# A change to a kernel

A Trainium2 kernel in raw Bass. Each change is traced through the code before it is run; then its result is given, and at the end why.

## The inputs

From the reference program:

~~~python
D_MODEL = 1024
BATCH = 1
SEQ = 512
DEPTH = 1
DEC_BATCH = 1
DEC_SEQ = 512
PAST_LEN = 128
GRID_W = 64
ROPE_THETA = 10000.0
Q_BLOCK = 128
RMS_EPS = 1e-6
GQA_HEADS = 8
GQA_KV_HEADS = 2
GQA_HEAD_DIM = 64
MLA_HEADS = 8
MLA_Q_LORA = 256
MLA_KV_LORA = 128
MLA_NOPE = 64
MLA_ROPE = 32
MLA_V = 64
D_GQA_OUT = GQA_HEADS * GQA_HEAD_DIM
D_MLA_OUT = MLA_HEADS * MLA_V
D_MIX = D_GQA_OUT + D_MLA_OUT
IN_SPLITS = (
    GQA_HEADS * GQA_HEAD_DIM,
    GQA_KV_HEADS * GQA_HEAD_DIM,
    GQA_KV_HEADS * GQA_HEAD_DIM,
    MLA_Q_LORA,
    MLA_KV_LORA,
    MLA_ROPE,
)
D_IN = sum(IN_SPLITS)
N_EXPERTS = 16
CAPACITY_FACTOR = 2
D_FF_EXPERT = 1024
kernel_name = "hybrid_gqa_mla_ec_moe_encoder"
_drawn_inputs = setup_inputs
def setup_inputs(seed: int = 0) -> dict:
    key = jax.random.key(seed)
    ks = jax.random.split(key, 24)
    f32 = jnp.float32
    def nrm(k, shape, fan_in):
        return jax.random.normal(k, shape, f32) * (fan_in ** -0.5)
    def gain(k, n):
        return 1.0 + 0.02 * jax.random.normal(k, (n,), f32)
    return {
        'x_prompt': jax.random.normal(ks[0], (BATCH, SEQ, D_MODEL), f32),
        'x_sample': jax.random.normal(ks[1], (DEC_BATCH, DEC_SEQ, D_MODEL), f32),
        'norm_attn': gain(ks[2], D_MODEL),
        'w_in': nrm(ks[3], (D_MODEL, D_IN), D_MODEL),
        'gqa_q_norm': gain(ks[4], GQA_HEAD_DIM),
        'gqa_k_norm': gain(ks[5], GQA_HEAD_DIM),
        'mla_q_a_norm': gain(ks[6], MLA_Q_LORA),
        'mla_w_uq': nrm(ks[7], (MLA_Q_LORA, MLA_HEADS * (MLA_NOPE + MLA_ROPE)), MLA_Q_LORA),
        'mla_q_nope_norm': gain(ks[8], MLA_NOPE),
        'mla_q_pe_norm': gain(ks[9], MLA_ROPE),
        'mla_kv_a_norm': gain(ks[10], MLA_KV_LORA),
        'mla_w_ukv': nrm(ks[11], (MLA_KV_LORA, MLA_HEADS * (MLA_NOPE + MLA_V)), MLA_KV_LORA),
        'mla_k_nope_norm': gain(ks[12], MLA_NOPE),
        'mla_k_pe_norm': gain(ks[13], MLA_ROPE),
        'out_norm_a': gain(ks[14], D_GQA_OUT),
        'out_norm_b': gain(ks[15], D_MLA_OUT),
        'w_o': nrm(ks[16], (D_MIX, D_MODEL), D_MIX),
        'norm_ffn': gain(ks[17], D_MODEL),
        'w_router': nrm(ks[18], (D_MODEL, N_EXPERTS), D_MODEL),
        'w_gate': nrm(ks[19], (N_EXPERTS, D_MODEL, D_FF_EXPERT), D_MODEL),
        'w_up': nrm(ks[20], (N_EXPERTS, D_MODEL, D_FF_EXPERT), D_MODEL),
        'w_down': nrm(ks[21], (N_EXPERTS, D_FF_EXPERT, D_MODEL), D_FF_EXPERT),
    }
def setup_inputs(seed=0):
    import zlib
    import numpy as np
    out = dict(_drawn_inputs(seed))
    spreads = {}
    factors = {'gqa_q_norm': 4.338,
     'gqa_k_norm': 3.893,
     'mla_q_a_norm': 3.763,
     'mla_q_nope_norm': 4.543,
     'mla_q_pe_norm': 6.606,
     'mla_k_nope_norm': 4.623,
     'mla_k_pe_norm': 7.026,
     'out_norm_a': 4.165,
     'out_norm_b': 4.308,
     'norm_ffn': 4.272}
    for name, (base, spread) in spreads.items():
        noise = np.random.default_rng([zlib.crc32(name.encode()), seed]).standard_normal(out[name].shape)
        drawn = base * np.exp(spread * noise) if base else spread * noise
        out[name] = __import__('jax').numpy.asarray(drawn.astype(out[name].dtype))
    for name, factor in factors.items():
        out[name] = (out[name] * factor).astype(out[name].dtype)
    return out
~~~

## The kernel

This version passes the check below. Parts that the changes do not touch are left out, as marked.

~~~python
from contextlib import ExitStack
import numpy as np
import concourse.bass as bass
from concourse import mybir
F32 = mybir.dt.float32
F32R = mybir.dt.float32r
U32 = mybir.dt.uint32
ALU = mybir.AluOpType
ACT = mybir.ActivationFunctionType
AX = mybir.AxisListType
P = 128
BANK = 512
EPS = 1e-6
SETS, SEQ, D = 2, 512, 1024
GRID_W, ROPE_THETA = 64, 10000.0
TS = SEQ // P
T = SETS * TS
KD = D // P
QH, KVH, HD = 8, 2, 64
MH, Q_LORA, KV_LORA, NOPE, PE_D, VD = 8, 256, 128, 64, 32, 64
QK = NOPE + PE_D
C_K = QH * HD
C_V = C_K + KVH * HD
C_CQ = C_V + KVH * HD
C_CKV = C_CQ + Q_LORA
C_KPE = C_CKV + KV_LORA
# ... lines 27 to 33 stand in the diff
EXPERTS, FF = 16, 1024
CAP = 2 * SEQ // EXPERTS
PAIRED = 32 + EXPERTS
CHUNK = 2 * D
RING = 6
# ... lines 39 to 45 stand in the diff
def rotary_tables():
    out = []
    for rot in (HD, PE_D):
        half = rot // 2
        inv = (ROPE_THETA ** (-np.arange(0, half, 2, dtype=np.float32) / half)).astype(np.float32)
        row = np.repeat(np.arange(SEQ // GRID_W, dtype=np.float32), GRID_W)
        col = np.tile(np.arange(GRID_W, dtype=np.float32), SEQ // GRID_W)
# ... lines 53 to 60 left out
class Phase:
# ... lines 62 to 65 left out
    def sem(self, name):
        self.sems.append(self.nc.alloc_semaphore(f"{name}_{self.suffix}"))
        return self.sems[-1]
# ... lines 69 to 72 left out
class Steps:
    def __init__(self, engine, sem):
        self.engine, self.sem, self.n = engine, sem, 0
    def did(self, instruction):
        instruction.then_inc(self.sem, 1)
        self.n += 1
    def wait(self):
        self.engine.wait_ge(self.sem, self.n)
def build(nc, a, out):
    x_dram = a["x"].rearrange("(t p) d -> t p d", p=P)
    out_rows = out.rearrange("(t p) d -> t p d", p=P)
    o_dram = nc.dram_tensor("attention_out", [T * P, D], F32).ap()
    o_rows = o_dram.rearrange("(t p) d -> t p d", p=P)
    h2_dram = nc.dram_tensor("h2", [T * P, D], F32).ap()
# ... lines 87 to 93 stand in the diff
        def banks(first, n):
            return ps[:, first:first + n, :].rearrange("p b c -> p (b c)")
        k = {}
        k["ident"] = sb("ident", [P, P])
        k["halves"] = sb("halves", [P, VD])
# ... lines 99 to 103 left out
        k["gcol"] = sb("gcol", [P, G_ROWS])
# ... lines 105 to 110 left out
        arena = shared_at + T * P * 4
        class Map:
            def __init__(self, at):
                self.at = at
            def __call__(self, name, shape, dt=F32):
                free = int(np.prod(shape[1:])) * 4
                t = nc.alloc_sbuf_tensor_at(name, shape, dt, offset=self.at)
                self.at += (free + 63) // 64 * 64
                return t
        sm = Map(shared_at)
        k["affT"] = sm("affT", [PAIRED, SEQ])
        k["places"] = sm("places", [PAIRED, 2, CAP])
        k["other"], k["best"], k["token"] = (sm(n, [PAIRED, CAP]) for n in ("other", "best", "token"))
        assert sm.at <= arena
# ... lines 125 to 132 stand in the diff
        ukv_raw = stage("ukv_raw", [P, UKV])
        assert stage.at <= temps_at
        tm = Map(temps_at)
        temps = {}
        temps["x"] = [tm(f"x{i}", [P, D]) for i in range(2)]
        hi_lo_at = tm.at
        tm.at += 2 * KD * P * 4
        sq_at = tm.at
        temps["sq"] = tm("sq", [P, D_IN])
        gains_at = tm.at
# ... lines 143 to 151 left out
        weights_at = temps_at + 33 * 1024 + 256
# ... lines 153 to 161 left out
        w["uqlo"] = wm("uqlo", [P, 2, UQ], F32R)
        w["ukvhi"] = wm("ukvhi", [P, UKV], F32R)
        w["ukvlo"] = wm("ukvlo", [P, UKV], F32R)
        end = nc.sbuf_usable_end // 64 * 64
        hl = Map(hi_lo_at)
        temps["xhi"] = [hl("xhi0", [P, KD, P], F32R), wm("xhi1", [P, KD, P], F32R)]
        temps["xlo"] = [hl("xlo0", [P, KD, P], F32R), wm("xlo1", [P, KD, P], F32R)]
        assert wm.at <= end and tm.at <= weights_at
# ... lines 170 to 182 stand in the diff
        att["rsum"] = am("rsum", [P, 2, TS])
        assert am.at <= small_at
        att["p"] = [bm(f"prob{i}", [P, SEQ]) for i in range(3)]
        att["ptlo"] = [bm(f"probTlo{i}", [P, TS, 2 * P], F32R) for i in range(2)]
        att["pthi"] = [Map(shared_at)("probThi0", [P, TS, 2 * P], F32R), bm("probThi1", [P, TS, 2 * P], F32R)]
        att["v"] = [bm(f"v{i}", [P, TS, 2, VD], F32R) for i in range(2)]
        att["ot"] = bm("ot", [P, SEQ])
        att["otv"] = bm("otv", [VD, SEQ])
# ... lines 191 to 239 left out
        raw_loaded = [ctx.enter_context(nc.semaphore(f"raw_loaded{i}")) for i in range(RING)]
        o_stored = ctx.enter_context(nc.semaphore("o_stored"))
        wo_loaded = ctx.enter_context(nc.semaphore("wo_loaded"))
# ... lines 243 to 245 left out
def project(phase, a, x_dram, k, tp, w, att, pj, q_rows, kv_rows, w_raw, uq_raw, ukv_raw, ps, banks, pj_dram, q_dram, kv_dram):
# ... lines 247 to 259 left out
    sem = phase.sem
    rows_ready, mla_ready = sem("rows_ready"), sem("mla_ready")
    x_loaded = [sem("x_loaded0"), sem("x_loaded1")]
    gains_loaded, const_loaded, tables_loaded = sem("gains_loaded"), sem("const_loaded"), sem("tables_loaded")
    w_loaded, u_loaded = [sem(f"w_loaded{i}") for i in range(KD)], sem("u_loaded")
# ... lines 265 to 270 left out
        sem(n) for n in ("lat_done", "lat_squared", "proj_done", "row_copied", "row_squared"))
# ... lines 272 to 274 left out
    ukv_done, kv_done = sem("ukv_done"), sem("kv_done")
    stat_l, stat_a, stat_k, stat_b = sem("stat_l"), sem("stat_a"), sem("stat_k"), sem("stat_b")
    rl_done, ra_done, rk_done, rb_done = sem("rl_done"), sem("ra_done"), sem("rk_done"), sem("rb_done")
    pj_stored, mla_stored = [sem(f"pj_stored{i}") for i in range(TS)], [sem(f"mla_stored{i}") for i in range(TS)]
    pj_back, mla_back = sem("pj_back"), sem("mla_back")
    vsteps, psteps = sem("vector_steps"), sem("pool_steps")
    def sync_program(sp):
        def load_x(t):
            sp.dma_start(x[t % 2][:], x_dram[t]).then_inc(x_loaded[t % 2], 16)
        load_x(0)
        for i in range(KD):
            if i == KD // 2:
# ... lines 287 to 293 stand in the diff
            load_x(t)
            u = t - TS
            if u >= 0:
                sp.wait_ge(rows_ready, u + 1)
# ... lines 298 to 304 stand in the diff
        sp.wait_ge(lat_done, T)
        sp.dma_start(pjB[:, :, 0:C_CQ], pj_dram).then_inc(pj_back, 16)
        for u in range(TS):
# ... lines 308 to 314 stand in the diff
        def rotate(rows_ap, heads, rot, tab_ap, tmp):
            v = rows_ap.rearrange("p h (a b q) -> p h a b q", a=2, b=2)
            tv = tmp.rearrange("p (h a b q) -> p h a b q", h=heads, a=2, b=2)
            sin = tab_ap[:, 1, :].rearrange("p (a b q) -> p a b q", a=2, b=2)
            for b in range(2):
                for i in range(2):
                    steps.did(engine.tensor_tensor(tv[:, :, i, b, :], v[:, :, i, 1 - b, :],
                                                sin[:, i, b, :].unsqueeze(1).to_broadcast([P, heads, rot // 4]), ALU.mult))
# ... lines 323 to 326 left out
        def row_norms(t):
            qk = pj[:, t % TS, 0:C_V].rearrange("p (h c) -> p h c", h=heads)
            engine.wait_ge(ra_done, t + 1)
# ... lines 330 to 335 left out
        def rotate_queries(t):
            q = pj[:, t % TS, 0:C_K].rearrange("p (h c) -> p h c", h=QH)
            steps.did(rotate(q, QH, HD, k["gq"][:, t % TS], ra[:, 0:C_K]))
        def rotate_keys(t):
            keys = pj[:, t % TS, C_K:C_V].rearrange("p (h c) -> p h c", h=KVH)
            rotate(keys, KVH, HD, k["gk"][:, t % TS], ra[:, C_K:C_V]).then_inc(rows_ready, 1)
            steps.wait()
# ... lines 343 to 353 stand in the diff
            def queries():
                engine.wait_ge(rb_done, u + 1)
                steps.did(engine.tensor_tensor(q[:, :, 0:NOPE], q[:, :, 0:NOPE], broadcast(rsb[:, 0:MH], MH, NOPE), ALU.mult))
            def queries_pe():
                steps.did(engine.tensor_tensor(q[:, :, NOPE:QK], q[:, :, NOPE:QK], broadcast(rsb[:, MH:2 * MH], MH, PE_D), ALU.mult))
                steps.wait()
                rotate(q[:, :, NOPE:QK], MH, PE_D, k["gqp"][:, i], ra[:, 0:MH * PE_D]).then_inc(mla_ready, 1)
                engine.wait_ge(mla_ready, u + 1)
            return shared_keys, keys, queries, queries_pe
        return row_norms, rotate_keys_pe, rotate_queries, rotate_keys, mla_parts
    def gpsimd_program(pool):
        steps = Steps(pool, psteps)
        pool.memset(tp["grow"][:], 1.0).then_inc(rows_set, 1)
# ... lines 367 to 372 left out
        pool.tensor_tensor(k["halves"][:], k["ident"][:, 0:VD], k["ident"][:, VD:P], ALU.add).then_inc(halves_ready, 1)
# ... lines 374 to 376 left out
        at = 0
        for name, n in (("gqa_q_norm", HD), ("gqa_k_norm", HD), ("mla_q_pe_norm", PE_D), ("mla_k_pe_norm", PE_D)):
            pool.dma_start(tp["gb"][:, at:at + n], a[name].partition_broadcast(P)).then_inc(tables_loaded, 16)
            at += n
        pool.wait_ge(const_loaded, 16)
        def inverse_root(dst, src, scale, done):
            steps.did(pool.tensor_scalar(src, src, scale, EPS, ALU.mult, ALU.add))
            steps.wait()
            pool.tensor_tensor(dst, src, k["minus_half"][:, 0:src.shape[1]], ALU.pow).then_inc(done, 1)
# ... lines 386 to 420 left out
        return query_roots, key_roots, *row_pieces(pool, steps)
    def tensor_program(pe):
        pe.wait_ge(ident_ready, 1)
# ... lines 424 to 430 stand in the diff
            if t:
                pe.wait_ge(xlo_done, 2 * t)
            for b in range(2):
# ... lines 434 to 446 left out
        def queries(u):
            pe.wait_ge(clo_done, u + 1)
            if u:
                pe.wait_ge(kv_done, 3 * u)
            for n in range(2):
                dst = u_ps[:, n * BANK:n * BANK + half]
# ... lines 453 to 465 left out
        def chunk(t, c, group):
            name, lo, up, dst = group
# ... lines 468 to 527 left out
    def scalar_program(act):
        def load_gains():
            act.wait_ge(rows_set, 1)
            act.dma_start(tp["grow"][G_ATTN:G_ATTN + KD, :], a["norm_attn"].rearrange("(r c) -> r c", c=P)).then_inc(first_gain, 16)
            for row, name, n in ((G_QA, "mla_q_a_norm", Q_LORA), (G_KVA, "mla_kv_a_norm", KV_LORA), (G_OUT, "out_norm_a", C_K),
                                 (G_OUT + C_K // P, "out_norm_b", MH * VD), (G_FFN, "norm_ffn", D)):
# ... lines 534 to 539 stand in the diff
                act.wait_ge(w_loaded[i], 16)
                gain = k["gattn"][:, i:i + 1]
# ... lines 542 to 548 stand in the diff
                               scale=k["gcol"][:, G_QA + i:G_QA + i + 1]).then_inc(whi_done, 1)
            act.activation(w["ukvhi"][:], ukv_raw[:], ACT.Copy, scale=k["gcol"][:, G_KVA:G_KVA + 1]).then_inc(whi_done, 1)
        def x_high(t):
            act.wait_ge(x_loaded[t % 2], 16 * (t // 2 + 1))
            for b in range(2):
# ... lines 554 to 556 left out
                act.activation(xhi[t % 2][:, 4 * b:4 * b + 4, :], xt_ps[b].rearrange("p (a c) -> p a c", a=4),
                               ACT.Copy).then_inc(xhi_done, 1)
            if t:
                x_square(t)
        def x_square(t):
# ... lines 562 to 566 left out
            act.activation(sq[:, 0:D], x[t % 2][:], ACT.Square, accum_out=ssx[:, t:t + 1]).then_inc(ssx_done, 1)
        def latent_rows(t):
# ... lines 569 to 576 left out
            act.activation(pj[:, t % TS, C_CQ:D_IN], lat_ps, ACT.Copy, scale=rx[:, t:t + 1]).then_inc(lat_copied, 1)
            act.wait_ge(lat_copied, t + 1)
            act.activation(sq[:, C_CQ:D_IN], pj[:, t % TS, C_CQ:D_IN], ACT.Square).then_inc(lat_squared, 1)
        def latents_high(u):
# ... lines 581 to 583 left out
            act.activation(chi[:], c_ps.rearrange("p (a c) -> p a c", a=3), ACT.Copy).then_inc(chi_done, 1)
        def queries(u):
            act.wait_ge(uq_done, u + 1)
            if u >= TS:
                act.wait_ge(mla_stored[u - TS], 32)
            act.activation(q_rows[:, u % TS].rearrange("p (n h) c -> p n (h c)", n=2),
                           ps[:, 6:8, 0:half], ACT.Copy).then_inc(q_copied, 1)
# ... lines 591 to 593 left out
        def rows(t):
            act.wait_ge(proj_done, t + 1)
            act.wait_ge(ssx_done, min(t + 2, T))
            act.wait_ge(stat_a, t)
            act.activation(pj[:, t % TS, 0:C_CQ], row_ps, ACT.Copy, scale=rx[:, t:t + 1]).then_inc(row_copied, 1)
            act.wait_ge(row_copied, t + 1)
            act.activation(sq[:, 0:C_V], pj[:, t % TS, 0:C_V], ACT.Square).then_inc(row_squared, 1)
        def keys_values(u):
            act.wait_ge(ukv_done, u + 1)
            nope = u_ps.rearrange("p (h c) -> p h c", h=MH)[:, :, 0:NOPE]
            value = u_ps.rearrange("p (h c) -> p h c", h=MH)[:, :, NOPE:NOPE + VD]
# ... lines 605 to 612 stand in the diff
        x_high(0)
        split_weights()
        act.wait_ge(gt_ready, 1)
        act.activation(k["gcol"][:], ps[:, 5, 0:G_ROWS], ACT.Copy).then_inc(gcol_ready, 1)
# ... lines 617 to 638 left out
    def vector_program(dve):
        steps = Steps(dve, vsteps)
        row_norms, rotate_keys_pe, rotate_queries, rotate_keys, mla_parts = row_pieces(dve, steps)
        def split_weights():
            dve.wait_ge(first_ready, 1)
            for i in range(KD):
                gain = k["gattn"][:, i:i + 1]
                dve.wait_ge(whi_done, 2 * i + 1)
                dve.scalar_tensor_tensor(out=w["latlo"][:, i, :], in0=w_raw[:, i, C_CQ:D_IN], scalar=gain,
                                         in1=w["lathi"][:, i, :].bitcast(F32), op0=ALU.mult, op1=ALU.subtract).then_inc(wlo_done, 1)
                dve.wait_ge(whi_done, 2 * i + 2)
                dve.scalar_tensor_tensor(out=w["rowlo"][:, i, :], in0=w_raw[:, i, 0:C_CQ], scalar=gain,
                                         in1=w["rowhi"][:, i, :].bitcast(F32), op0=ALU.mult, op1=ALU.subtract).then_inc(wlo_done, 1)
        def split_up_weights():
            for i in range(2):
                dve.wait_ge(whi_done, 2 * KD + 1 + i)
                dve.scalar_tensor_tensor(out=w["uqlo"][:, i, :], in0=uq_raw[:, i, :], scalar=k["gcol"][:, G_QA + i:G_QA + i + 1],
                                         in1=w["uqhi"][:, i, :].bitcast(F32), op0=ALU.mult, op1=ALU.subtract).then_inc(wlo_done, 1)
            dve.wait_ge(whi_done, 2 * KD + 3)
            dve.scalar_tensor_tensor(out=w["ukvlo"][:], in0=ukv_raw[:], scalar=k["gcol"][:, G_KVA:G_KVA + 1],
                                     in1=w["ukvhi"][:].bitcast(F32), op0=ALU.mult, op1=ALU.subtract).then_inc(wlo_done, 1)
# ... lines 660 to 675 left out
        def scale_gain():
            dve.wait_ge(gcol_ready, 1)
            dve.tensor_scalar(k["gcol"][:, G_QN:G_QN + 1], k["gcol"][:, G_QN:G_QN + 1], float(QK) ** -0.5, None,
                              ALU.mult).then_inc(gcol_ready, 1)
        def x_low(t):
            for b in range(2):
                dve.wait_ge(xhi_done, 2 * t + b + 1)
                cols = slice(4 * b, 4 * b + 4)
                dve.tensor_tensor(xlo[t % 2][:, cols, :], xt_ps[b].rearrange("p (a c) -> p a c", a=4),
                                  xhi[t % 2][:, cols, :].bitcast(F32), ALU.subtract).then_inc(xlo_done, 1)
# ... lines 686 to 694 left out
        def latent_norms(t):
# ... lines 696 to 698 left out
            dve.tensor_scalar(row[:, C_CQ:C_CKV], row[:, C_CQ:C_CKV], rsl[:, 0:1], None, ALU.mult).then_inc(c_normed, 1)
# ... lines 700 to 707 left out
        def query_stats(u):
# ... lines 709 to 711 left out
            dve.tensor_reduce(ssb[:, MH:2 * MH], squares[:, :, NOPE:QK], AX.X, ALU.add).then_inc(stat_b, 1)
        def key_stats(u):
            dve.wait_ge(kv_done, 3 * u + 1)
            dve.tensor_reduce(ssk, sqk[:].rearrange("p (h c) -> p h c", h=MH), AX.X, ALU.add).then_inc(stat_k, 1)
# ... lines 716 to 764 left out
def attend(phase, project_signals, a, k, att, wo, ps, banks, o_rows, o_stored, wo_loaded):
    rows_ready, mla_ready, kv_done, proj_done, row_copied, pj_back, mla_back, xlo_done, clo_done, halves_ready = (
        project_signals[n] for n in ("rows_ready", "mla_ready", "kv_done", "proj_done", "row_copied", "pj_back", "mla_back",
                                     "xlo_done", "clo_done", "halves_ready"))
    STEPS = 8
    ALL = SETS * HEADS
    units = [(g, i) for g in range(ALL) for i in range(TS)]
# ... lines 772 to 788 stand in the diff
    sem = phase.sem
    prep_ready, prep_hi, prep_lo = sem("prep_ready"), sem("prep_hi"), sem("prep_lo")
# ... lines 791 to 807 stand in the diff
        elif g == QH:
            engine.wait_ge(mla_back, 32)
        elif g == HEADS:
            engine.wait_ge(rows_ready, T)
        elif g == HEADS + QH:
            engine.wait_ge(mla_ready, T)
    def pair_cols(u):
        return slice(u % 2 * P, (u % 2 + 1) * P)
    def sync_program(sp, route_first, route_second, route_rest):
        def store_heads(s, h0, h1):
            cols = slice(h0 * VD, h1 * VD)
            sp.wait_ge(o_done, HEADS * s + h1)
            sp.dma_start(o_rows[TS * s:TS * (s + 1), :, cols].rearrange("t p d -> p t d"),
                         att["rows"][s][0][:, :, cols]).then_inc(o_stored, 16)
# ... lines 822 to 835 left out
    def gpsimd_program(pool, query_roots, key_roots, row_norms, rotate_keys_pe, rotate_queries, rotate_keys, mla_parts):
# ... lines 837 to 849 left out
        def split_output_weights(pool, i):
            gain, raw = k["gcol"][:, G_OUT + i:G_OUT + i + 1], wo["raw"][:, i % 4, :]
            pool.wait_ge(wo_loaded, 16 * (KD // 2) if i >= KD - 4 else 16 * 2)
            pool.tensor_scalar(raw, raw, gain, None, ALU.mult).then_inc(wo_scaled, 1)
            pool.wait_ge(wo_scaled, i + 1)
            pool.tensor_copy(wo["hi"][:, i, :], raw).then_inc(wo_hi, 1)
            pool.wait_ge(wo_hi, i + 1)
# ... lines 857 to 862 stand in the diff
            wait_for_rows(pool, g)
            if n >= 2:
                pool.wait_ge(pv_done, TS // 2 * keys[n - 1])
            v = att["v"][n % 2]
            pool.tensor_copy(v[:, :, 0, :], value_of(g)).then_inc(vhi_done, 1)
            pool.wait_ge(vhi_done, n + 1)
# ... lines 869 to 878 stand in the diff
            if kind == "k":
                wait_for_rows(pe, g)
            if n:
                pe.wait_ge(prep_lo, n)
            for i in range(TS):
# ... lines 884 to 892 stand in the diff
            g, i = units[u]
            if i == 0:
                pe.wait_ge(prep_lo, prep_index["q", g] + 1)
            if u >= 3:
# ... lines 897 to 903 stand in the diff
            else:
                pe.matmul(dst, qhi[q][0:QK, cols], khi[kk][0:QK, :], start=True, stop=False)
                pe.matmul(dst, qhi[q][0:QK, cols], klo[kk][0:QK, :], start=False, stop=False)
                last = pe.matmul(dst, qlo[q][0:QK, cols], khi[kk][0:QK, :], start=False, stop=True)
            last.then_inc(score_ready, 1)
# ... lines 909 to 916 left out
        def values(m):
            g, qi = units[2 * m]
            pe.wait_ge(ptlo_done, 2 * m + 2)
            if qi == 0:
                pe.wait_ge(vlo_done, key_of[g] + 1)
                if g == 0:
                    pe.wait_ge(kv_done, 3 * T)
# ... lines 924 to 934 left out
        def transpose_output(g):
            pe.wait_ge(ot_added, g + 1)
            if g:
                pe.wait_ge(o_done, g)
            if g == 0:
                pe.wait_ge(halves_ready, 1)
            for i in range(TS):
                dst, cols = ps[:, O_BANK, i * VD:(i + 1) * VD], slice(i * P, (i + 1) * P)
# ... lines 943 to 950 left out
        for u in range(NU + STEPS):
# ... lines 952 to 970 left out
            elif u == NU + 4:
                product(0, 2)
                o_transposes(1, 0)
                product(0, 3)
        route_rest()
    def scalar_program(act, rows, queries, keys_values, o_high, route_rest):
# ... lines 977 to 997 stand in the diff
        act.wait_ge(proj_done, T - 1)
        prepare("k", 0)
        rows(T - 1)
        prepare("q", 0)
        queries(T - 1)
        for u in range(NU + STEPS):
            if u >= 9 and (u - 9) % TS == 0:
# ... lines 1005 to 1008 left out
                if g % HEADS < QH:
                    if g:
                        act.wait_ge(o_ready, g)
                    act.activation(ot[:], ps[:, OT_BANK, :], ACT.Copy).then_inc(ot_added, 1)
                else:
                    act.activation(otv[:], ps[VD:P, OT_BANK, :], ACT.Copy).then_inc(ot_copied, 1)
            for kind, g in due.get(u, []):
                prepare(kind, g)
            if 1 <= u <= NU:
# ... lines 1018 to 1021 left out
                act.activation(att["p"][v % 3][:], ps[:, S_BANKS[v % 3], :], ACT.Exp, bias=att["nmax"][:, v:v + 1],
                               accum_out=att["sum"][:, v:v + 1]).then_inc(exp_done, 1)
            if u == 2:
                keys_values(T - 1)
            if 0 <= u - 3 < NU:
# ... lines 1027 to 1030 left out
                act.activation(pthi[v // 2 % 2][:, :, pair_cols(v)],
                               ps[:, T_BANKS[v % 2], :].rearrange("p (a c) -> p a c", a=TS), ACT.Copy).then_inc(pthi_done, 1)
# ... lines 1033 to 1037 left out
    def vector_program(dve, row_stats, query_stats, key_stats, rb_done, rk_done, o_low, route_rest):
        def prepare(kind, g):
            n = prep_index[kind, g]
            h = g % HEADS
            dve.wait_ge(prep_hi, n + 1)
            src = ps[:, PREP, :]
            if h < QH and kind == "q":
                dst = qhi[g % 2]
# ... lines 1046 to 1057 stand in the diff
        LAST = T - 1
        prepare("k", 0)
        row_stats(LAST)
        prepare("q", 0)
        for u in range(NU + STEPS):
            if u >= 9 and (u - 9) % TS == 0 and (u - 9) // TS % HEADS >= QH:
                g = (u - 9) // TS
                dve.wait_ge(ot_copied, g // HEADS * MH + g % HEADS - QH + 1)
                dve.wait_ge(o_ready, g)
                dve.tensor_tensor(ot[0:VD, :], ps[0:VD, OT_BANK, :], otv[:], ALU.add).then_inc(ot_added, 1)
            if 0 <= u - 4 < NU:
# ... lines 1069 to 1071 left out
                dve.tensor_tensor(ptlo[v // 2 % 2][:, :, cols], ps[:, T_BANKS[v % 2], :].rearrange("p (a c) -> p a c", a=TS),
                                  pthi[v // 2 % 2][:, :, cols].bitcast(F32), ALU.subtract).then_inc(ptlo_done, 1)
            if u < NU:
                dve.wait_ge(score_ready, u + 1)
# ... lines 1076 to 1079 left out
            if u >= 10 and (u - 10) % TS == 0:
                g = (u - 10) // TS
                h = g % HEADS
                pj, rsum = rows_of(g)[0], att["rsum"][:, g % 2, :]
                dve.wait_ge(exp_done, TS * (g + 1))
                dve.reciprocal(rsum, att["sum"][:, TS * g:TS * (g + 1)]).then_inc(rsum_done, 1)
                dve.wait_ge(o_ready, g + 1)
                dve.wait_ge(rsum_done, g + 1)
                dve.tensor_tensor(pj[:, :, h * VD:(h + 1) * VD],
                                  ps[:, O_BANK, 0:TS * VD].rearrange("p (i c) -> p i c", i=TS),
                                  rsum.unsqueeze(2).to_broadcast([P, TS, VD]), ALU.mult).then_inc(o_done, 1)
# ... lines 1091 to 1104 left out
def load_chunk(sp, a, moe, raw_loaded, slot, name, e, i):
    src = a[name][bass.ds(e, 1), 2 * i * P:2 * (i + 1) * P, :].rearrange("e (k p) n -> p (e k) n", p=P)
    dst = moe["raw"][slot][:].rearrange("p (k n) -> p k n", k=2)
    sp.dma_start(dst, src).then_inc(raw_loaded[slot], 16)
def route(phase, a, x_dram, k, wo, moe, ps, banks, o_rows, out_rows, h2_rows, raw_loaded, o_stored, attend_signals):
    exp_done, ptlo_done, ot_added, o_done, score_ready, prep_lo, pt_ready, wo_lo, preps = (
# ... lines 1111 to 1114 left out
    UNITS, ALL = SETS * HEADS * TS, SETS * HEADS
# ... lines 1116 to 1128 left out
    sem = phase.sem
# ... lines 1130 to 1161 left out
        steps = Steps(pool, psteps)
# ... lines 1163 to 1173 left out
        pool.tensor_tensor(wr[:], wr[:], k["gcol"][:, G_FFN:G_FFN + KD].unsqueeze(2).to_broadcast([P, KD, EXPERTS]),
                           ALU.mult).then_inc(wr_scaled, 1)
# ... lines 1176 to 1326 left out
    def vector_pieces(dve):
        steps = Steps(dve, vsteps)
# ... lines 1329 to 1371 left out
        def top_eight(part, tokens, r):
            values, places = k["gates"][:, part, 8 * r:8 * r + 8], k["idx8"][:, part, 8 * r:8 * r + 8]
            rows = k["affT"][:, tokens]
# ... lines 1375 to 1385 left out
        def merge():
            first, second = k["gates"][:, 0, :], k["gates"][:, 1, CAP - 1::-1]
            place, step = k["places"][:, 0, :], k["places"][:, 1, :]
            steps.did(dve.scalar_tensor_tensor(out=step, in0=k["idx8"][:, 1, CAP - 1::-1], scalar=float(SEQ - P),
                                               in1=place, op0=ALU.add, op1=ALU.subtract))
            steps.did(dve.tensor_tensor(k["other"][:], first, second, ALU.is_lt))
            steps.wait()
            steps.did(dve.tensor_tensor(step, step, k["other"][:], ALU.mult))
# ... lines 1394 to 1437 left out
def experts(phase, a, k, moe, ps, banks, out, h2_dram, raw_loaded, route_signals):
    raw, hi, lo = moe["raw"], moe["hi"], moe["lo"]
# ... lines 1440 to 1455 left out
    sem = phase.sem
# ... lines 1457 to 1522 left out
    def tensor_program(pe):
# ... lines 1524 to 1527 left out
        def gate_up(e, i):
            first = isinstance(e, int) and e == 0
# ... lines 1530 to 1612 left out
    def scalar_program(act):
# ... lines 1614 to 1627 left out
        def turn(e, more):
# ... lines 1629 to 1646 left out
            for n in range(2):
                act.activation(y[:, n * BANK:(n + 1) * BANK], ps[:, Y[n], :], ACT.Copy,
                               scale=moe["gT"][:, bass.ds(e - 1, 1)]).then_inc(y_done, 1)
# ... lines 1650 to 1675 left out
        for n in range(2):
            act.wait_ge(y_half, n + 1)
            act.activation(y[:, n * BANK:(n + 1) * BANK], ps[:, G[n], :], ACT.Copy,
                           scale=moe["gT"][:, LAST:LAST + 1]).then_inc(y_done, 1)
# ... lines 1680 to 1746 left out
def project_and_attend(nc, a, x_dram, k, temps, w, att, wo, pj, q_rows, kv_rows, w_raw, uq_raw, ukv_raw,
                       ps, banks, o_rows, o_stored, wo_loaded, pj_dram, q_dram, kv_dram, moe, out_rows, h2_rows, raw_loaded, out, h2_dram):
    with Phase(nc, "p") as phase:
# ... lines 1750 to 1755 left out
        with nc.Block() as block:
            @block.sync
            def _(sp):
# ... lines 1759 to 1762 left out
            def _(pool):
# ... lines 1764 to 1767 left out
            def _(pe):
# ... lines 1769 to 1771 left out
            def _(act):
# ... lines 1773 to 1775 left out
            def _(dve):
# ... lines 1777 to 1797 left out
~~~

## The check

Each version is built for the chip and then run in the instruction-level simulator with its race detector on. The run must end, and the outputs must be finite and agree with the reference within bounds. A version can fail by a data race, a semaphore race, a deadlock, NaN or inf, wrong values, a read of memory that it has not written, or a refusal by the build. The simulator fills memory that was never written with NaN and refuses most reads of bytes that still belong to an earlier tile. The race detector takes semaphore waits and drains, with what follows from them, as order. Queue order serves between TensorE's matmuls and transposes, except in the row-tile case below; on another engine it does not order a compute instruction's write after an earlier compute instruction's read, whatever the distance. It also counts as data races, when nothing orders them, two engines on one PSUM bank and 32-partition quadrant, reads included; two matmuls from different row tiles of one tiling mode into one bank and quadrant; and two Pool instructions in which different Q7 cores both read or both write the same 16 partitions, the cores being counted from each operand's start partition. A wait on an engine's compute instruction covers its earlier compute instructions. Most reads of SBUF or PSUM bytes last written under another tensor's name are refused, padding included.

## Change 1, to the kernel above

~~~diff
--- before.py
+++ after.py
@@ -27,7 +27,8 @@
 D_IN = C_KPE + PE_D
 UQ = MH * QK
 UKV = MH * (NOPE + VD)
-KB = NOPE + PE_D + VD
+K_NOPE = MH * NOPE
+KV_ROW = K_NOPE + PE_D + MH * VD
 HEADS = QH + MH
 GROUP = QH // KVH
 O_PARTS = [(0, QH), (QH, QH + MH // 2), (QH + MH // 2, HEADS)]
@@ -39,7 +40,7 @@
 GU_CHUNKS, DOWN_CHUNKS = 8, 4
 CHUNKS = GU_CHUNKS + DOWN_CHUNKS
 GATE_UP = ("w_gate", "w_up")
-G_ATTN, G_QA, G_KVA, G_OUT, G_QN, G_KN, G_FFN, G_ROWS = 0, 8, 10, 11, 19, 20, 21, 29
+G_ATTN, G_QA, G_KVA, G_OUT, G_QN, G_KN, G_FFN, G_KN2, G_ROWS = 0, 8, 10, 11, 19, 20, 21, 29, 30
 TAB = 2 * (HD + PE_D)
 STATS = QH + KVH + 3
 LAT = D_IN - C_CQ
@@ -87,7 +88,7 @@
     h2_rows = h2_dram.rearrange("(t p) d -> t p d", p=P)
     pj_dram = nc.dram_tensor("first_pj", [P, TS, C_CQ], F32).ap()
     q_dram = nc.dram_tensor("first_q", [P, TS, MH * QK], F32).ap()
-    kv_dram = nc.dram_tensor("first_kv", [P, TS, MH * KB], F32).ap()
+    kv_dram = nc.dram_tensor("first_kv", [P, TS, KV_ROW], F32).ap()
     with ExitStack() as ctx:
         sb = lambda name, shape, dt=F32: ctx.enter_context(nc.sbuf_tensor(name, shape, dt))
         ps = ctx.enter_context(nc.psum_tensor("ps", [P, 8, BANK], F32))
@@ -125,8 +126,8 @@
         rows = Map(arena)
         pj = rows("pj", [P, TS, D_IN])
         q_rows = rows("q_rows", [P, TS, MH, QK])
-        kv_rows = rows("kv_rows", [P, TS, MH, KB])
-        temps_at = rows.at
+        kv_rows = rows("kv_rows", [P, TS, KV_ROW])
+        temps_at = max(rows.at, arena + RING * CHUNK * 4, arena + (KD * D_IN + 2 * UQ + UKV) * 4)
         stage = Map(arena)
         w_raw = stage("w_raw", [P, KD, D_IN])
         uq_raw = stage("uq_raw", [P, 2, UQ])
@@ -170,13 +171,18 @@
         bm = Map(weights_at)
         first_rows = (bm("pjB", [P, TS, HEADS * VD]),)
         assert bm.at <= latents_end
-        first_rows += (bm("q_rowsB", [P, TS, MH, QK]), bm("kv_rowsB", [P, TS, MH, KB]))
+        first_rows += (bm("q_rowsB", [P, TS, MH, QK]), bm("kv_rowsB", [P, TS, KV_ROW]))
+        bm.at = max(bm.at, weights_at + (KD + 4) * D * 4)
         am = Map(temps_at)
         att = {}
         att["rows"] = [first_rows, (pj, q_rows, kv_rows)]
         att["hi"] = [[am(f"{n}hi{i}", [P, SEQ], F32R) for i in range(2)] for n in "qk"]
         att["lo"] = [[am(f"{n}lo{i}", [P, SEQ], F32R) for i in range(2)] for n in "qk"]
         assert am.at <= sq_at
+        am = Map(sq_at)
+        att["hi"][1].append(am("khi2", [P, SEQ], F32R))
+        att["lo"][1].append(am("klo2", [P, SEQ], F32R))
+        assert am.at <= gains_at
         am = Map(gains_at)
         att["nmax"] = am("nmax", [P, SETS * HEADS * TS])
         att["sum"] = am("psum", [P, SETS * HEADS * TS])
@@ -287,7 +293,9 @@
                 load_x(1)
             sp.dma_start(w_raw[:, i, :], a["w_in"][i * P:(i + 1) * P, :]).then_inc(w_loaded[i], 16)
         sp.dma_start(uq_raw[:], a["mla_w_uq"].rearrange("(k p) n -> p k n", p=P)).then_inc(u_loaded, 16)
-        sp.dma_start(ukv_raw[:], a["mla_w_ukv"]).then_inc(u_loaded, 16)
+        first = NOPE + VD
+        sp.dma_start(ukv_raw[:, 0:UKV - first], a["mla_w_ukv"][:, first:UKV]).then_inc(u_loaded, 16)
+        sp.dma_start(ukv_raw[:, UKV - first:UKV], a["mla_w_ukv"][:, 0:first]).then_inc(u_loaded, 16)
         for t in range(2, T):
             sp.wait_ge(xt_ready, 2 * (t - 1))
             sp.wait_ge(ssx_done, t - 1)
@@ -298,7 +306,7 @@
                 sp.dma_start(pj_dram[:, u, :], pj[:, u, 0:C_CQ]).then_inc(pj_stored[u], 16)
                 sp.wait_ge(mla_ready, u + 1)
                 sp.dma_start(q_dram[:, u, :], q_rows[:, u].rearrange("p h c -> p (h c)")).then_inc(mla_stored[u], 16)
-                sp.dma_start(kv_dram[:, u, :], kv_rows[:, u].rearrange("p h c -> p (h c)")).then_inc(mla_stored[u], 16)
+                sp.dma_start(kv_dram[:, u, :], kv_rows[:, u]).then_inc(mla_stored[u], 16)
         pjB, qB, kvB = att["rows"][0]
         for u in range(TS):
             sp.wait_ge(pj_stored[u], 16)
@@ -308,7 +316,7 @@
             sp.wait_ge(mla_stored[u], 32)
         sp.wait_ge(proj_done, T)
         sp.dma_start(qB[:].rearrange("p t h c -> p t (h c)"), q_dram).then_inc(mla_back, 16)
-        sp.dma_start(kvB[:].rearrange("p t h c -> p t (h c)"), kv_dram).then_inc(mla_back, 16)
+        sp.dma_start(kvB[:], kv_dram).then_inc(mla_back, 16)
     def row_pieces(engine, steps):
         def broadcast(col, n, m):
             return col.unsqueeze(2).to_broadcast([P, n, m])
@@ -343,11 +351,10 @@
             engine.wait_ge(rows_ready, t + 1)
         def mla_parts(u):
             i = u % TS
-            kn, q = kv_rows[:, i, :, 0:NOPE], q_rows[:, i]
+            kn, q = kv_rows[:, i, 0:K_NOPE].rearrange("p (h c) -> p h c", h=MH), q_rows[:, i]
             def shared_keys():
                 engine.wait_ge(kv_done, 3 * u + 3)
-                steps.did(engine.tensor_copy(kv_rows[:, i, :, NOPE:QK],
-                                          pj[:, i, C_KPE:D_IN].unsqueeze(1).to_broadcast([P, MH, PE_D])))
+                steps.did(engine.tensor_copy(kv_rows[:, i, K_NOPE:K_NOPE + PE_D], pj[:, i, C_KPE:D_IN]))
             def keys():
                 engine.wait_ge(rk_done, u + 1)
                 steps.did(engine.tensor_tensor(kn, kn, broadcast(rsk, MH, NOPE), ALU.mult))
@@ -424,7 +431,7 @@
         pe.wait_ge(first_gain, 16)
         pe.transpose(ps[:, 6, 0:KD], tp["grow"][0:KD, :], k["ident"][0:KD, 0:KD]).then_inc(first_turned, 1)
         def gain_transposes():
-            pe.wait_ge(gains_loaded, 7 * 16)
+            pe.wait_ge(gains_loaded, 8 * 16)
             pe.transpose(ps[:, 5, 0:G_ROWS], tp["grow"][:], k["ident"][0:G_ROWS, 0:G_ROWS]).then_inc(gt_ready, 1)
         def x_transposes(t):
             pe.wait_ge(x_loaded[t % 2], 16 * (t // 2 + 1))
@@ -534,6 +541,8 @@
                 act.dma_start(tp["grow"][row:row + n // P, :], a[name].rearrange("(r c) -> r c", c=P)).then_inc(gains_loaded, 16)
             for row, name in ((G_QN, "mla_q_nope_norm"), (G_KN, "mla_k_nope_norm")):
                 act.dma_start(tp["grow"][row:row + 1, 0:NOPE], a[name].rearrange("(r c) -> r c", r=1)).then_inc(gains_loaded, 16)
+            act.dma_start(tp["grow"][G_KN2:G_KN2 + 1, NOPE:2 * NOPE],
+                          a["mla_k_nope_norm"].rearrange("(r c) -> r c", r=1)).then_inc(gains_loaded, 16)
         def split_weights():
             act.wait_ge(first_ready, 1)
             for i in range(KD):
@@ -542,7 +551,7 @@
                 act.activation(w["lathi"][:, i, :], w_raw[:, i, C_CQ:D_IN], ACT.Copy, scale=gain).then_inc(whi_done, 1)
                 act.activation(w["rowhi"][:, i, :], w_raw[:, i, 0:C_CQ], ACT.Copy, scale=gain).then_inc(whi_done, 1)
         def split_up_weights():
-            act.wait_ge(u_loaded, 32)
+            act.wait_ge(u_loaded, 48)
             act.wait_ge(gcol_ready, 1)
             for i in range(2):
                 act.activation(w["uqhi"][:, i, :], uq_raw[:, i, :], ACT.Copy,
@@ -605,8 +614,8 @@
             if u:
                 act.wait_ge(stat_k, u)
             act.activation(sqk[:].rearrange("p (h c) -> p h c", h=MH), nope, ACT.Square).then_inc(kv_done, 1)
-            act.activation(kv_rows[:, u % TS, :, 0:NOPE], nope, ACT.Copy).then_inc(kv_done, 1)
-            act.activation(kv_rows[:, u % TS, :, QK:KB], value, ACT.Copy).then_inc(kv_done, 1)
+            act.activation(kv_rows[:, u % TS, 0:K_NOPE].rearrange("p (h c) -> p h c", h=MH), nope, ACT.Copy).then_inc(kv_done, 1)
+            act.activation(kv_rows[:, u % TS, K_NOPE + PE_D:KV_ROW].rearrange("p (h c) -> p h c", h=MH), value, ACT.Copy).then_inc(kv_done, 1)
         load_gains()
         act.wait_ge(first_turned, 1)
         act.activation(k["gattn"][:], ps[:, 6, 0:KD], ACT.Copy).then_inc(first_ready, 1)
@@ -772,17 +781,30 @@
     NU = len(units)
     qhi, khi = att["hi"]
     qlo, klo = att["lo"]
+    paired = lambda kind, g: kind == "k" and g % HEADS >= QH + 2
+    bare = lambda kind, g: kind == "k" and g % HEADS > QH
+    second = lambda kind, g: paired(kind, g) and g % 2 == 1
     preps, key_of = [], {}
     for g in range(ALL):
         h = g % HEADS
-        if h >= QH or h % GROUP == 0:
+        if (h >= QH or h % GROUP == 0) and not second("k", g):
             preps.append(("k", g))
-        key_of[g] = sum(1 for kind, _ in preps if kind == "k") - 1
+        if paired("k", g) and not second("k", g):
+            preps.append(("k", g + 1))
+        key_of[g] = sum(1 for kind, other in preps if kind == "k" and other <= g) - 1
         preps.append(("q", g))
     prep_index = {p: n for n, p in enumerate(preps)}
+    transposed = [sum(1 for p in preps[:n + 1] if not second(*p)) for n in range(len(preps))]
+    buffer_of, last_head, freed = {}, {}, {}
+    for g in range(ALL):
+        h = g % HEADS
+        buffer_of[g] = h // GROUP if h < QH else 0 if h % 2 == 0 else 2 - (h - QH) // 2 % 2
+        if ("k", g) in prep_index and buffer_of[g] in last_head:
+            freed[g] = TS * (last_head[buffer_of[g]] + 1)
+        last_head[buffer_of[g]] = g
     due = {}
     for kind, g in preps:
-        due.setdefault(max(0, TS * (g - 1) + (0 if kind == "k" else 2)) if g else -1, []).append((kind, g))
+        due.setdefault(max(0, TS * (g - 1 - second(kind, g)) + (0 if kind == "k" else 2)) if g else -1, []).append((kind, g))
     PREP, S_BANKS, T_BANKS, OT_BANK, O_BANK = 0, (1, 2, 3), (4, 5), 6, 7
     PAIRS = NU // 2
     pthi, ptlo, ot, otv = (att[n] for n in ("pthi", "ptlo", "ot", "otv"))
@@ -791,17 +813,20 @@
     score_ready, max_done, exp_done = sem("score_ready"), sem("max_done"), sem("exp_done")
     pt_ready, pthi_done, ptlo_done, pv_done = sem("pt_ready"), sem("pthi_done"), sem("ptlo_done"), sem("pv_done")
     vhi_done, vlo_done, ot_copied, o_ready, ot_added = sem("vhi_done"), sem("vlo_done"), sem("ot_copied"), sem("o_ready"), sem("ot_added")
-    rsum_done, o_done = sem("rsum_done"), sem("o_done")
+    rsum_done, o_done, pe_copied = sem("rsum_done"), sem("o_done"), sem("pe_copied")
     wo_hi, wo_scaled, wo_lo = sem("wo_hi"), sem("wo_scaled"), sem("wo_lo")
     def rows_of(g):
         return att["rows"][g // HEADS]
+    def place(h):
+        return (h - QH - 1) % MH
     def value_of(g):
         pj, _, kv_rows = rows_of(g)
         h = g % HEADS
         if h < QH:
             c = C_V + h // GROUP * HD
             return pj[:, :, c:c + HD]
-        return kv_rows[:, :, h - QH, QK:KB]
+        c = K_NOPE + PE_D + place(h) * VD
+        return kv_rows[:, :, c:c + VD]
     def wait_for_rows(engine, g):
         if g == 0:
             engine.wait_ge(pj_back, 16)
@@ -857,6 +882,8 @@
             pool.tensor_tensor(wo["lo"][:, i, :], raw, wo["hi"][:, i, :].bitcast(F32), ALU.subtract).then_inc(wo_lo, 1)
         split_after = {HEADS + GROUP: (0, 1), HEADS + QH: (2, 3), HEADS + QH + 1: (4,), HEADS + QH + 2: (5,),
                        HEADS + QH + 3: (6,), HEADS + QH + 4: (7,)}
+        copies = {QH: (2, 0, 0), QH + 1: (1, TS * QH, 2),
+                  HEADS + QH: (2, TS * (HEADS - 2), 4), HEADS + QH + 1: (1, TS * (HEADS + QH), 6)}
         keys = [g for kind, g in preps if kind == "k"]
         pool.wait_ge(proj_done, T)
         for n, g in enumerate(keys):
@@ -869,10 +896,21 @@
             pool.tensor_tensor(v[:, :, 1, :], value_of(g), v[:, :, 0, :].bitcast(F32), ALU.subtract).then_inc(vlo_done, 1)
             if n == 1:
                 finish_rows()
+            if g in copies:
+                to, unused, count = copies[g]
+                pool.wait_ge(vlo_done, n + 1)
+                pool.wait_ge(prep_lo, prep_index["k", g // HEADS * HEADS + QH] + 1)
+                if unused:
+                    pool.wait_ge(score_ready, unused)
+                for m, part in enumerate((khi, klo)):
+                    pool.tensor_copy(part[to][NOPE:QK, :], part[0][NOPE:QK, :].bitcast(F32)).then_inc(pe_copied, 1)
+                    pool.wait_ge(pe_copied, count + m + 1)
             for i in split_after.get(g, ()):
                 split_output_weights(pool, i)
     def tensor_program(pe, first_key, finish_tile, o_transposes, product, route_rest):
         def prepare(kind, g):
+            if second(kind, g):
+                return
             n = prep_index[kind, g]
             pj, q_rows, kv_rows = rows_of(g)
             h = g % HEADS
@@ -884,9 +922,11 @@
                 if h < QH:
                     c = h * HD if kind == "q" else C_K + h // GROUP * HD
                     src, dst = pj[:, i, c:c + HD], ps[0:HD, PREP, i * P:(i + 1) * P]
+                elif kind == "k":
+                    c, width = place(h) * NOPE, 2 * NOPE if paired(kind, g) else NOPE if h > QH else QK
+                    src, dst = kv_rows[:, i, c:c + width], ps[0:width, PREP, i * P:(i + 1) * P]
                 else:
-                    src = q_rows[:, i, h - QH, :] if kind == "q" else kv_rows[:, i, h - QH, 0:QK]
-                    dst = ps[0:QK, PREP, i * P:(i + 1) * P]
+                    src, dst = q_rows[:, i, h - QH, :], ps[0:QK, PREP, i * P:(i + 1) * P]
                 last = pe.transpose(dst, src, k["ident"][:])
             last.then_inc(prep_ready, 1)
         def scores(u):
@@ -897,7 +937,9 @@
                 pe.wait_ge(exp_done, u - 2)
             elif u:
                 pe.wait_ge(row_copied, T)
-            dst, q, kk, cols = ps[:, S_BANKS[u % 3], :], g % 2, key_of[g] % 2, slice(i * P, (i + 1) * P)
+            if i == 0 and g % HEADS in (QH + 1, QH + 3):
+                pe.wait_ge(pe_copied, 4 * (g // HEADS) + (2 if g % HEADS == QH + 1 else 4))
+            dst, q, kk, cols = ps[:, S_BANKS[u % 3], :], g % 2, buffer_of[g], slice(i * P, (i + 1) * P)
             if g % HEADS < QH:
                 pe.matmul(dst, qhi[q][:, cols], khi[kk][:], start=True, stop=False)
                 last = pe.matmul(dst, qhi[q][:, cols], klo[kk][:], start=False, stop=True)
@@ -977,21 +1019,24 @@
         def prepare(kind, g):
             n = prep_index[kind, g]
             h = g % HEADS
-            act.wait_ge(prep_ready, n + 1)
+            act.wait_ge(prep_ready, transposed[n])
             if kind == "q":
                 dst = qhi[g % 2]
                 if g >= 2:
                     act.wait_ge(score_ready, TS * (g - 1))
             else:
-                dst = khi[key_of[g] % 2]
-                if key_of[g] >= 2:
-                    act.wait_ge(score_ready, TS * (g - 1))
+                dst = khi[buffer_of[g]]
+                if g in freed:
+                    act.wait_ge(score_ready, freed[g])
             src = ps[:, PREP, :]
             if h < QH and kind == "q":
                 act.activation(dst[0:HD, :], src[0:HD, :], ACT.Copy, scale=float(HD) ** -0.5).then_inc(prep_hi, 1)
             elif h < QH:
                 act.activation(dst[0:HD, :], src[0:HD, :], ACT.Copy)
                 act.activation(dst[HD:P, :], src[0:HD, :], ACT.Copy).then_inc(prep_hi, 1)
+            elif bare(kind, g):
+                part, gain = (slice(NOPE, P), G_KN2) if second(kind, g) else (slice(0, NOPE), G_KN)
+                act.activation(dst[0:NOPE, :], src[part, :], ACT.Copy, scale=k["gcol"][part, gain:gain + 1]).then_inc(prep_hi, 1)
             else:
                 gain = G_QN if kind == "q" else G_KN
                 act.activation(dst[0:QK, :], src[0:QK, :], ACT.Copy, scale=k["gcol"][0:QK, gain:gain + 1]).then_inc(prep_hi, 1)
@@ -1046,12 +1091,17 @@
                 dve.scalar_tensor_tensor(out=dst[HD:P, :], in0=src[0:HD, :], scalar=float(HD) ** -0.5,
                                          in1=dst[0:HD, :].bitcast(F32), op0=ALU.mult, op1=ALU.subtract).then_inc(prep_lo, 1)
             elif h < QH:
-                kk = key_of[g] % 2
+                kk = buffer_of[g]
                 for part in (slice(0, HD), slice(HD, P)):
                     last = dve.tensor_tensor(klo[kk][part, :], src[0:HD, :], khi[kk][part, :].bitcast(F32), ALU.subtract)
                 last.then_inc(prep_lo, 1)
+            elif bare(kind, g):
+                part, gain = (slice(NOPE, P), G_KN2) if second(kind, g) else (slice(0, NOPE), G_KN)
+                hi, lo = khi[buffer_of[g]], klo[buffer_of[g]]
+                dve.scalar_tensor_tensor(out=lo[0:NOPE, :], in0=src[part, :], scalar=k["gcol"][part, gain:gain + 1],
+                                         in1=hi[0:NOPE, :].bitcast(F32), op0=ALU.mult, op1=ALU.subtract).then_inc(prep_lo, 1)
             else:
-                hi, lo = (qhi[g % 2], qlo[g % 2]) if kind == "q" else (khi[key_of[g] % 2], klo[key_of[g] % 2])
+                hi, lo = (qhi[g % 2], qlo[g % 2]) if kind == "q" else (khi[buffer_of[g]], klo[buffer_of[g]])
                 gain = G_QN if kind == "q" else G_KN
                 dve.scalar_tensor_tensor(out=lo[0:QK, :], in0=src[0:QK, :], scalar=k["gcol"][0:QK, gain:gain + 1],
                                          in1=hi[0:QK, :].bitcast(F32), op0=ALU.mult, op1=ALU.subtract).then_inc(prep_lo, 1)
~~~

### Trace

**1. Hunks in order, no judgement.**
- `KB` becomes `K_NOPE` = 512 and `KV_ROW` = 512+32+512 = 1056; `kv_dram`, `kv_rows` and `kv_rowsB` take this row.
- `G_KN2` = 29, `G_ROWS` = 30; `grow` gains one row and `gcol` one column.
- `temps_at` becomes a max of three; `bm.at` gets a floor; `khi2` and `klo2` are placed at `sq_at`.
- `ukv_raw` arrives in two DMAs, heads rotated by one; `u_loaded` goes to 48.
- The kv store, load-back, `shared_keys` and `keys_values` use the new row.
- `gains_loaded` goes to 8*16, with one more gain DMA.
- `preps`, `key_of`, `transposed`, `buffer_of`, `freed` and `due` are rebuilt; `place` is added.
- Pool copies rows 64:96 of `khi[0]`/`klo[0]` into buffers 2 and 1, semaphore `pe_copied`.
- PE transposes two heads at once; ACT and DVE gain a `bare` branch that reads PSUM partitions 0:64 or 64:128.

**2. Sizes.** `D_IN` = 1184. Old rows: 18944 + 12288 + 20480 = 51712 bytes. New rows: 18944 + 12288 + 16896 = 48128. The stage map: 37888 + 6144 + 4096 = 48128. The ring: 6*2048*4 = 49152. So `temps_at` = arena + 49152, and `stage.at <= temps_at` holds. The `bm` map: 16384 + 12288 + 16896 = 45568, raised to 12*1024*4 = 49152, exactly its earlier value. `khi2` and `klo2` take 4096 bytes against 4736 in `sq`, so `am.at <= gains_at` holds.

**3. Does the rotation keep each head's columns?** `ukv_raw[:, 0:896]` holds weight columns 128:1024 and `[896:1024]` holds 0:128. Place j is therefore MLA head (j+1)%8. `place(8)` = 7, `place(9)` = 0, `place(10)` = 1, `place(11)` = 2, `place(15)` = 6. Head 8 reads c = 448, width 96: its nope columns 448:512, then the shared rotary part 512:544. Heads 10 and 11 read 64:192, which is places 1 and 2. Heads 14 and 15 read 320:448. Values start at 544 + place*64, ending at 1056 for head 8. `rsk` is indexed by place in both statistics and scaling. The layout is consistent.

**4. Gains.** Five gains from the first loop, two single and one new give eight DMAs, matching `8 * 16`. Row 29 holds the key gain in columns 64:128 and the memset's 1.0 elsewhere; after the transpose `gcol[64:128, 29]` is the gain for the second head. The three up-weight DMAs give 48. Both counts agree.

**5. Prep order.** Set 0 gives k0,q0,q1,q2,q3,k4,q4..q7,k8,q8,k9,q9,k10,k11,q10,q11,k12,k13,q12 and so on. Due for g=10: k10 at 36, k11 at 4*(11-1-1) = 36, q10 at 38, q11 at 42. Due stays monotone. `key_of[10]` counts keys 0,4,8,9,10, giving 4; `key_of[11]` = 5. For k11, `transposed` equals the value for k10, as PE returns without an increment. PE's next prep waits `prep_lo` for n, which includes k11. No count is missing.

**6. Buffers.** `buffer_of`: g 0-3 use 0, 4-7 use 1, 8 uses 0, 9 uses 2, 10 uses 0, 11 uses 1, 12 uses 0, 13 uses 2, 14 uses 0, 15 uses 1, 16-19 use 0. `freed[8]` = 16, `freed[10]` = 36, `freed[11]` = 32, `freed[12]` = 44, `freed[13]` = 40, `freed[16]` = 60. k10 is due at u=36 and needs scores 0..35. Each threshold covers the last user. The ring closes without a cycle at these trips.

**7. Pool copies.** At g=8 the copy goes to buffer 2, rows 64:96, after `prep_lo` for k8. At g=9 it goes to buffer 1 after `score_ready` 32, the last use by g=7. `pe.wait_ge(pe_copied, 2)` stands before g=9's scores and 4 before g=11's. In set 1, g=24 waits 56 (g=13 was the last on buffer 2) and g=25 waits 96. k16 overwrites `khi[0]` rows 64:128 only after score 60, which follows PE's wait on 4 copies. Rows 64:96 of `khi2` and `klo2` are thus written under their own names before they are read. Whether another tile left out shares the `sq` bytes during attention cannot be seen.

**8. PSUM bank 0 with two readers.** For k10/k11, DVE may read `src[0:64]` while ACT reads `src[64:128]`. Those are quadrants 0-1 and 2-3, so the bank-and-quadrant rule is not broken.

**9. Is the new ACT operand legal?** `act.activation(dst[0:NOPE, :], src[part, :], ACT.Copy, scale=k["gcol"][part, ...])` with part 64:128 reads PSUM from partition 64 and writes SBUF from 0. It has one SBUF input, the scale, so no pair of SBUF starts differs. Printed GQA code already shifts lanes the other way, `dst[HD:P, :]` from `src[0:HD, :]`.

**10. Is the new DVE operand set legal?** The instruction is
`dve.scalar_tensor_tensor(out=lo[0:NOPE, :], in0=src[part, :], scalar=k["gcol"][part, gain:gain + 1], in1=hi[0:NOPE, :].bitcast(F32), ...)`.
For g=10, `part` = 0:64: in0 is PSUM at partition 0, the scalar is SBUF at 0, in1 is SBUF at 0. All agree.
For g=11, `second("k", 11)` is true, since 11%16 >= 10 and 11 is odd. Then `part` = 64:128: in0 is PSUM at 64; the scalar is `gcol[64:128, 29:30]`, SBUF starting at partition 64, as `k["gcol"]` comes from `sb(...)`; in1 is `khi[1][0:64]`, SBUF starting at partition 0.
The Trainium skill (VectorE page, two Vector instructions with no wait between them) states that the compiler back end compares the start partitions of the SBUF inputs of `scalar_tensor_tensor`, pointer scalar included, and refuses the instruction with NCC_IBIR297 when they differ. Here they are 64 and 0. The exception named there concerns a pointer scalar in PSUM, which this is not.

**11. Is this shape present in the passing code?** `qlo` rows HD:P use an immediate `scalar=float(HD) ** -0.5` with one SBUF input. The `klo` split for GQA has one SBUF input beside PSUM. The old MLA branch starts everything at 0. The 64-against-0 pair is new, and it is emitted for g = 11, 13, 15, 27, 29 and 31.

**12. Weighing.** Layout, counts, buffer reuse and quadrants close on the printed lines. The DVE low-part instruction for each second head has two SBUF inputs at different start partitions, independent of schedule, and it is met while building for the chip, before any run. The unseen use of the `sq` bytes ranks behind it as merely possible. The forecast is a refusal by the build.

Verdict before the run: the build refuses it (chance of passing: 8 in 100).

### Result

The version passed the check. It also gave the right result on a Trainium2 chip.

## Why change 1 passed

A near version failed with a data race:

~~~text
RaceCondition: Single-core race (core 0)
WRITE(woraw_111) without proper synchronization with prior op READ(prob0_99) which is PE instruction #1701, but this WRITE is only synchronized with PE instructions through #1684. The current op is SDMA packets on HWDGE queue of SP (qSPDynamicHW) engines 0,1,2,3,4,5,6,7,8,9,10,11,12,13,14,15 (#38 on engine 0).
Prior Instruction I-3242 :  PE Matmult wait:S[ptlo_done_p]>=68 out=[dt.float32@ps_set+2560:[[4096, 128], [1, 128]]] in=[dt.float32@ident_set:[[128, 128], [1, 128]], dt.float32@prob0_99_set:[[512, 128], [1, 128]]] start_tensor_calc=True stop_tensor_calc=True is_transpose=True tile_size=(128, 128) tile_position=(0, 0) 
[cut]
~~~

From that version to this one:

~~~diff
--- before.py
+++ after.py
@@ -173,4 +173,5 @@
         assert bm.at <= latents_end
         first_rows += (bm("q_rowsB", [P, TS, MH, QK]), bm("kv_rowsB", [P, TS, KV_ROW]))
+        bm.at = max(bm.at, weights_at + (KD + 4) * D * 4)
         am = Map(temps_at)
         att = {}
~~~

The easiest break was in the space above `weights_at`. The old first-set rows filled 16384 + 12288 + 20480 = 49152 bytes there. With `kv_rowsB` as `[P, TS, KV_ROW]` the sum is 45568, so `prob0`, the next tile from `bm`, would start 3584 bytes lower. `bm.at = max(bm.at, weights_at + (KD + 4) * D * 4)` puts it back at 12 * 4096 = 49152.

The size matches eight `wo["hi"]` slices plus four `wo["raw"]` slots (`i % 4`). Their placement is left out, so the match is likely, but the message names `woraw` and `prob0`. Without the floor, a DMA on SP's queue writes `woraw` while a PE transpose, #1701, may still read `prob0`. That write is ordered with PE only through #1684. The deciding rule comes from the check: a DMA's write and an engine's earlier read of the same bytes need semaphore waits or drains, with what follows from them, to order them. In the kernel before the change, the larger `KB` row kept these tiles apart with no floor written. Here the floor does it, so no wait is needed between the two.

The DVE form that the trace rejected also built. This version passed the simulator and, separately, gave the right result on a chip.

The trace in hindsight. Step 10 went wrong. It took `scalar=k["gcol"][part, gain:gain + 1]` at partition 64 with `in1=hi[0:NOPE, :].bitcast(F32)` at 0 as a certain refusal. The VectorE page's sentence on NCC_IBIR297, read literally, covers this pair, and the result disagrees with it. Which part of the sentence is too wide, no run shows.

The same page's hang model was not applied. `in0=src[part, :]` is in PSUM, so there is only one SBUF tensor input and `is_A` is false; the pointer scalar sets `hold_next`. The printed operands showed before the run that no hang follows; they did not show that the build accepts the form. A near-certain forecast was too strong on that one sentence. Step 12 repeats the error. Step 11 also misnames a tile: the instruction with `scalar=float(HD) ** -0.5` writes `dst[HD:P, :]`, and `dst` is `qhi[g % 2]`, so the low part of a GQA query lies in rows HD:P of `qhi`, not of `qlo`.

Step 2 computed 45568 and 49152 correctly but never asked which tile the floor keeps clear, so the one real risk was left as arithmetic. The other numbers of step 2 recount correctly.

To carry over. When a tile in a hand-placed map shrinks, check which later tiles move down and whether they now share bytes with a buffer that another map places over the same base. For a VectorE operand pair in different quadrants, apply the page's hang model to the tensor inputs as well as its sentence on the build's refusal.
